# A change to a kernel

A Trainium2 kernel in Tile. Each change is traced through the code before it is run; then its result is given, and at the end why.

## The inputs

From the reference program:

~~~python
D_MODEL = 1024
BATCH = 1
SEQ = 2048
DEPTH = 1
CHUNK = 64
N_MIXERS = 2
N_RWKV = (DEPTH + N_MIXERS - 1) // N_MIXERS
N_GLA = DEPTH // N_MIXERS
D_FF = 4 * D_MODEL
NORM_EPS = 1e-5
RWKV_HEAD = 64
RWKV_HEADS = D_MODEL // RWKV_HEAD
N_SHIFT_MIX = 6
DECAY_LORA = max(32, int(round(1.8 * D_MODEL ** 0.5 / 32)) * 32)
A_LORA = max(32, int(round(1.8 * D_MODEL ** 0.5 / 32)) * 32)
GATE_LORA = max(32, int(round(0.6 * D_MODEL ** 0.8 / 32)) * 32)
GN_EPS = 1e-5 * RWKV_HEAD
GLA_HEADS = 4
GLA_QK = D_MODEL // 2
GLA_V = D_MODEL
GLA_DK = GLA_QK // GLA_HEADS
GLA_DV = GLA_V // GLA_HEADS
GLA_GATE_LORA = 16
GLA_GATE_NORMALIZER = 16.0
GLA_IN = 2 * GLA_QK + 2 * GLA_V + GLA_GATE_LORA
kernel_name = "rwkv7_gla_interleaved_hybrid"
_drawn_inputs = setup_inputs
def setup_inputs(seed: int = 0) -> dict:
    key = jax.random.key(seed)
    ks = jax.random.split(key, 32)
    f32 = jnp.float32
    def nrm(k, shape, scale):
        return jax.random.normal(k, shape, f32) * scale
    D = D_MODEL
    return {
        "x": nrm(ks[0], (BATCH, SEQ, D), 1.0),
        "norm_mix_g": 1.0 + nrm(ks[1], (DEPTH, D), 0.02),
        "norm_ffn_g": 1.0 + nrm(ks[2], (DEPTH, D), 0.02),
        "mlp_up": nrm(ks[3], (DEPTH, D, D_FF), D ** -0.5),
        "mlp_down": nrm(ks[4], (DEPTH, D_FF, D), D_FF ** -0.5),
        "rwkv_mu": jax.random.uniform(ks[5], (N_RWKV, N_SHIFT_MIX, D), f32),
        "rwkv_w_rkv": nrm(ks[6], (N_RWKV, 3, D, D), D ** -0.5),
        "rwkv_w0": nrm(ks[7], (N_RWKV, D), 1.0),
        "rwkv_w1": nrm(ks[8], (N_RWKV, D, DECAY_LORA), D ** -0.5),
        "rwkv_w2": nrm(ks[9], (N_RWKV, DECAY_LORA, D), 0.1 * DECAY_LORA ** -0.5),
        "rwkv_a0": nrm(ks[10], (N_RWKV, D), 0.1),
        "rwkv_a1": nrm(ks[11], (N_RWKV, D, A_LORA), D ** -0.5),
        "rwkv_a2": nrm(ks[12], (N_RWKV, A_LORA, D), 0.1 * A_LORA ** -0.5),
        "rwkv_g1": nrm(ks[13], (N_RWKV, D, GATE_LORA), D ** -0.5),
        "rwkv_g2": nrm(ks[14], (N_RWKV, GATE_LORA, D), GATE_LORA ** -0.5),
        "rwkv_k_k": 0.85 + nrm(ks[15], (N_RWKV, D), 0.02),
        "rwkv_k_a": 1.0 + nrm(ks[16], (N_RWKV, D), 0.02),
        "rwkv_r_k": nrm(ks[17], (N_RWKV, RWKV_HEADS, RWKV_HEAD), 0.1),
        "rwkv_lnx_w": 1.0 + nrm(ks[18], (N_RWKV, D), 0.02),
        "rwkv_lnx_b": nrm(ks[19], (N_RWKV, D), 0.02),
        "rwkv_w_o": nrm(ks[20], (N_RWKV, D, D), D ** -0.5),
        "gla_w_in": nrm(ks[21], (N_GLA, D, GLA_IN), D ** -0.5),
        "gla_w_gk2": nrm(ks[22], (N_GLA, GLA_GATE_LORA, GLA_QK), GLA_GATE_LORA ** -0.5),
        "gla_b_gk2": nrm(ks[23], (N_GLA, GLA_QK), 0.1),
        "gla_gnorm_g": 1.0 + nrm(ks[24], (N_GLA, GLA_DV), 0.02),
        "gla_w_o": nrm(ks[25], (N_GLA, GLA_V, D), GLA_V ** -0.5),
        "final_g": 1.0 + nrm(ks[26], (D,), 0.02),
    }
def setup_inputs(seed=0):
    import zlib
    import numpy as np
    out = dict(_drawn_inputs(seed))
    spreads = {}
    factors = {'norm_ffn_g': 9.527,
     'rwkv_w1': 8.0,
     'rwkv_w2': 8.0,
     'rwkv_k_k': 200.0,
     'rwkv_k_a': 5.045,
     'rwkv_lnx_w': 43.894,
     'rwkv_lnx_b': 40.767,
     'final_g': 22.292}
    for name, (base, spread) in spreads.items():
        noise = np.random.default_rng([zlib.crc32(name.encode()), seed]).standard_normal(out[name].shape)
        drawn = base * np.exp(spread * noise) if base else spread * noise
        out[name] = __import__('jax').numpy.asarray(drawn.astype(out[name].dtype))
    for name, factor in factors.items():
        out[name] = (out[name] * factor).astype(out[name].dtype)
    return out
~~~

## The kernel

This version passes the check below. Parts that the changes do not touch are left out, as marked.

~~~python
import math
from contextlib import ExitStack, nullcontext
import concourse.bass as bass
import concourse.tile as tile
from concourse import mybir
from concourse.masks import make_identity
from concourse._compat import with_exitstack
F32 = mybir.dt.float32
F32R = mybir.dt.float32r
AF = mybir.ActivationFunctionType
ALU = mybir.AluOpType
AX = mybir.AxisListType
PSUM = bass.MemoryType.PSUM
DRAM = bass.MemoryType.DRAM
P = 128
T = 2048
D = 1024
KT = D // P
FT = 4 * D // P
NH = 16
TB = 512
NB = T // TB
WIN = 128
NWB = TB // WIN
CH = 32
NC = WIN // CH
KAPPA = math.exp(-0.5)
SHIFT = KAPPA * WIN / 2
NORM_EPS = 1e-5
GN_EPS = 1e-5 * 64
(V_G, V_MR, V_MK, V_MV, V_MW, V_MA, V_MG, V_W0, V_A0, V_KK, V_KA, V_RK, V_FFN, V_FIN) = range(14)
@with_exitstack
def trunk(ctx: ExitStack, tc, xt, vecs, lnw, lnb, wr, wk, wv, w1a1, w2, a2,
          g1m, g1t, g2m, g2t, wo, up, down, outT):
    nc = tc.nc
    const = ctx.enter_context(tc.tile_pool(name="const", bufs=1))
    dram = ctx.enter_context(tc.tile_pool(name="dram", bufs=1, space=DRAM))
    ident = const.tile([P, P], F32, tag="ident", name="ident")
    make_identity(nc, ident)
    id4 = const.tile([P, 32], F32, tag="id4", name="id4")
    for q in range(4):
        nc.gpsimd.tensor_copy(id4[32 * q:32 * q + 32], ident[32 * q:32 * q + 32, 32 * q:32 * q + 32])
    vec = const.tile([P, 14, KT], F32, tag="vec", name="vec")
    nc.sync.dma_start(vec, vecs)
    d_ar = [dram.tile([NWB, P, KT, NC, 64], F32, tag=f"d_ar{i}", name=f"d_ar{i}") for i in range(NB)]
    d_bk = [dram.tile([NWB, P, KT, NC, 64], F32, tag=f"d_bk{i}", name=f"d_bk{i}") for i in range(NB)]
    d_ec = [dram.tile([P, KT, NWB], F32, tag=f"d_ec{i}", name=f"d_ec{i}") for i in range(NB)]
    d_v = [dram.tile([TB, 2, 512], F32, tag=f"d_v{i}", name=f"d_v{i}") for i in range(NB)]
    d_bon = [dram.tile([P, NWB, 16], F32, tag=f"d_bon{i}", name=f"d_bon{i}") for i in range(NB)]
    d_g = [dram.tile([TB, 2, 512], F32, tag=f"d_g{i}", name=f"d_g{i}") for i in range(NB)]
    d_hn = [dram.tile([P, KT, TB + 1], F32, tag=f"d_hn{i}", name=f"d_hn{i}") for i in range(NB)]
    class Env:
        def __init__(self, sb, ps, **k):
            self.sb, self.ps = sb, ps
            self.__dict__.update(k)
    def wload(e, src, name, rows=P, cols=512, dup=False, tag="w", pool=None):
        bufs = e.wb if tag == "w" else 2
        raw = e.sb.tile([P, 512], F32, tag="wraw", name=f"{name}_w", bufs=e.wr)
        if dup:
            nc.sync.dma_start(raw[0:rows, 0:cols], src)
            nc.sync.dma_start(raw[rows:2 * rows, 0:cols], src)
            rows = 2 * rows
        else:
            nc.sync.dma_start(raw[0:rows, 0:cols], src)
        hi = (pool or e.sb).tile([P, 512], F32R, tag=tag + "h", name=f"{name}_wh", bufs=bufs)
        lo = (pool or e.sb).tile([P, 512], F32R, tag=tag + "l", name=f"{name}_wl", bufs=bufs)
# ... lines 67 to 71 left out
    def wkept(e, src, key, name, keep):
        t = e.sb.tile([P, 2, 512], F32R, tag="w", name=f"{name}_wt", bufs=e.wb)
        if key in d_w:
            nc.sync.dma_start(t.bitcast(F32), d_w[key])
        else:
            raw = e.sb.tile([P, 512], F32, tag="wraw", name=f"{name}_w", bufs=e.wr)
# ... lines 78 to 82 left out
            if keep:
                d_w[key] = dram.tile([P, 2, 512], F32, tag=f"d_{key}", name=f"d_{key}")
                stores.append((d_w[key], t.bitcast(F32)))
        return t[:, 0, :], t[:, 1, :]
    def mm3(out, lhs, rhs, first, last):
        nc.tensor.matmul(out, lhs[0], rhs[0], start=first, stop=False)
        nc.tensor.matmul(out, lhs[0], rhs[1], start=False, stop=False)
        nc.tensor.matmul(out, lhs[1], rhs[0], start=False, stop=last)
    def split(e, src, name):
        hi = e.sb.tile([P, TB], F32R, tag="sh", name=f"{name}h", bufs=e.xb)
        lo = e.sb.tile([P, TB], F32R, tag="sl", name=f"{name}l", bufs=e.xb)
        nc.scalar.copy(hi, src)
        nc.vector.tensor_tensor(lo, src, hi, ALU.subtract)
        return hi, lo
    ones32 = const.tile([P, 33], F32, tag="ones32", name="ones32")
    nc.vector.memset(ones32[:, 0:32], 1.0)
    nc.vector.memset(ones32[:, 32:33], 1.0 / 32.0)
    def norm_sum(h, name, sb, ps, tag, tb, nb=1, late=False, stag="rb"):
        s = sb.tile([P, TB], F32, tag=stag, name=f"{name}c", bufs=1)
        if late:
            pss = ps.tile([P, TB], F32, tag=tag, name=f"{name}s", bufs=nb)
            for k in range(KT):
                sq = sb.tile([P, TB], F32, tag="t0", name=f"{name}q{k}", bufs=tb)
                nc.scalar.activation(sq, h[k], AF.Square)
                j = k % 4
                nc.tensor.matmul(pss[32 * j:32 * j + 32], ones32[:, 0:32], sq, start=(k < 4), stop=(k >= 4),
                                 skip_group_check=True, tile_position=(0, 32 * j))
            nc.scalar.copy(s, pss)
            return s, ones32[:, 32:33]
        else:
            nc.scalar.activation(s, h[0], AF.Square)
            for k in range(1, KT):
                sq = sb.tile([P, TB], F32, tag="t0", name=f"{name}q{k}", bufs=tb)
# ... lines 116 to 118 left out
    def norm_root(so, name, sb, ps, tag, nb=1):
        s, one = so
        pt = ps.tile([P, NWB], F32, tag=tag, name=f"{name}t", bufs=nb)
        for tt in range(NWB):
            nc.tensor.matmul(pt[:, tt:tt + 1], s[:, tt * P:tt * P + P], one, start=(tt == 0), stop=True, skip_group_check=True)
        rs = sb.tile([P, NWB], F32, tag="rs", name=f"{name}r", bufs=2)
        nc.vector.tensor_scalar(out=rs, in0=pt, scalar1=1.0 / D, scalar2=NORM_EPS, op0=ALU.mult, op1=ALU.add)
        nc.vector.reciprocal(rs, rs)
        nc.scalar.sqrt(rs, rs)
        return rs
    def norm_rows(rs, name, ps, tag, nb=1):
        pb = ps.tile([P, TB], F32, tag=tag, name=f"{name}b", bufs=nb)
        for tt in range(NWB):
            nc.tensor.matmul(pb[:, tt * P:tt * P + P], rs[:, tt:tt + 1].to_broadcast((P, P)), ident,
                             start=(tt == 0), stop=True, skip_group_check=True)
        return pb
    def norm(h, name, sb, ps, tag, tb, nb=1, late=False, stag="rb"):
        return norm_rows(norm_root(norm_sum(h, name, sb, ps, tag, tb, nb, late, stag), name, sb, ps, tag, nb), name, ps, tag, nb)
    ommu = const.tile([P, 6, KT], F32, tag="ommu", name="ommu")
    nc.vector.tensor_scalar(out=ommu, in0=vec[:, V_MR:V_MR + 6, :], scalar1=-1.0, scalar2=1.0, op0=ALU.mult, op1=ALU.add)
    def mixed(e, hk, vmu, name, parts=True):
        res = []
        for k in range(KT):
            h = hk(k)
            if parts:
                x32 = e.sb.tile([P, TB], F32, tag="t0", name=f"{name}_{k}", bufs=e.tb)
            elif e.xw:
                x32 = e.sb.tile([P, TB], F32, tag="x32", name=f"{name}_{k}", bufs=e.xw)
            else:
                if k == 0:
                    xall = e.sb.tile([P, KT, TB + 1], F32, tag="hn", name=f"{name}_all")
                x32 = xall[:, k, 0:TB]
            nc.scalar.activation(x32, h[:, 1:TB + 1], AF.Copy, scale=ommu[:, vmu - V_MR, k:k + 1])
            nc.vector.scalar_tensor_tensor(x32, h[:, 0:TB], vec[:, vmu, k:k + 1], x32, ALU.mult, ALU.add)
            res.append(split(e, x32, f"{name}_{k}") if parts else x32)
        return res
    def wraw(e, src, name, cols=512):
        w = e.sb.tile([P, 512], F32, tag="wraw", name=name, bufs=e.wr)
        nc.sync.dma_start(w[:, 0:cols], src)
        return w
    def reload_hn(e, i, name):
        def hk(k):
            h = e.sb.tile([P, TB + 1], F32, tag="xs", name=f"{name}{i}_{k}", bufs=e.xs)
            nc.sync.dma_start(h, d_hn[i][:, k, :])
            return h
        return hk
    def v_proj(e, i, hk, parts=True):
        xs_ = mixed(e, hk, V_MV, f"xv{i}", parts)
        for par in range(2):
            pv = [e.ps.tile([P, 512], F32, tag="mm", name=f"pv{i}_{par}_{tt}", bufs=e.mm) for tt in range(NWB)]
            for k in range(KT):
                w = (wload if parts else wraw)(e, wv[par, k], f"v{i}_{par}_{k}")
                for tt in range(NWB):
                    c = slice(tt * P, tt * P + P)
                    if parts:
                        mm3(pv[tt], (xs_[k][0][:, c], xs_[k][1][:, c]), w, k == 0, k == KT - 1)
                    else:
                        nc.tensor.matmul(pv[tt], xs_[k][:, c], w, start=(k == 0), stop=(k == KT - 1))
                yield
            for tt in range(NWB):
                vs = e.sb.tile([P, TB + 1], F32, tag="xs" if parts and tt % 2 else "vs", name=f"vs{i}_{par}_{tt}", bufs=2)[:, 0:512]
                nc.scalar.copy(vs, pv[tt])
                nc.gpsimd.dma_start(d_v[i][tt * P:tt * P + P, par, :], vs)
    def g_proj(e, i, hk):
        xs_ = mixed(e, hk, V_MG, f"xg{i}", False)
        pt = e.ps.tile([P, TB], F32, tag="mm", name=f"pt{i}", bufs=e.mm)
        w = wraw(e, g1t, f"g1t{i}", cols=256)
        for k in range(KT):
            j = k % 4
            nc.tensor.matmul(pt[32 * j:32 * j + 32], w[:, k * 32:k * 32 + 32], xs_[k], start=(k < 4), stop=(k >= 4),
                             skip_group_check=True, tile_position=(0, 32 * j))
        ts = e.sb.tile([P, TB], F32, tag="t0", name=f"ts{i}", bufs=e.tb)
        nc.scalar.copy(ts, pt)
        yield
        pg = e.ps.tile([P, TB], F32, tag="mm", name=f"pg{i}", bufs=e.mm)
        for hf in range(2):
            w = wraw(e, g1m[hf], f"g1{i}_{hf}")
            for kk in range(4):
                k = hf * 4 + kk
                nc.tensor.matmul(pg, w[:, kk * P:kk * P + P], xs_[k], start=(k == 0), stop=(k == KT - 1))
        pt = e.ps.tile([P, TB], F32, tag="mm", name=f"pu{i}", bufs=e.mm)
        nc.tensor.matmul(pt[0:32], id4, ts, start=True, stop=True)
        yield
        s32 = e.sb.tile([P, TB], F32, tag="t0", name=f"sg{i}", bufs=e.tb)
        nc.scalar.activation(s32, pg, AF.Sigmoid)
        G = split(e, s32, f"sg{i}")
        t32 = e.sb.tile([P, TB], F32, tag="t0", name=f"st{i}", bufs=e.tb)
        nc.scalar.activation(t32[0:32], pt[0:32], AF.Sigmoid)
        G3 = e.sb.tile([P, TB], F32R, tag="G3", name=f"G3{i}")
        nc.scalar.copy(G3[0:32], t32[0:32])
        nc.vector.tensor_tensor(G3[32:64], t32[0:32], G3[0:32], ALU.subtract)
        nc.scalar.copy(G3[64:96], t32[0:32])
        for par in range(2):
            w = wload(e, g2m[par], f"g2{i}_{par}")
            raw = e.sb.tile([P, 512], F32, tag="wraw", name=f"g2t{i}_{par}", bufs=e.wr)
            for q in range(3):
                nc.sync.dma_start(raw[32 * q:32 * q + 32], g2t[par])
            w3 = e.sb.tile([P, 512], F32R, tag="wh", name=f"g23{i}_{par}", bufs=e.wb)
            nc.scalar.copy(w3[0:96], raw[0:96])
            nc.vector.tensor_tensor(w3[64:96], raw[64:96], w3[64:96], ALU.subtract)
            for tt in range(NWB):
                c = slice(tt * P, tt * P + P)
                pm = e.ps.tile([P, 512], F32, tag="mm", name=f"pm{i}_{par}_{tt}", bufs=e.mm)
                mm3(pm, (G[0][:, c], G[1][:, c]), w, True, False)
                nc.tensor.matmul(pm, G3[0:96, c], w3[0:96], start=False, stop=True)
                gs = e.sb.tile([P, TB + 1], F32, tag="vs", name=f"gs{i}_{par}_{tt}", bufs=2)[:, 0:512]
                nc.scalar.copy(gs, pm)
                nc.gpsimd.dma_start(d_g[i][tt * P:tt * P + P, par, :], gs)
            yield
    pm_, pe_ = ExitStack(), ExitStack()
    am = pm_.enter_context(tc.tile_pool(name="am", bufs=1, side="right"))
    psm = pm_.enter_context(tc.tile_pool(name="psm", bufs=1, space=PSUM, side="right"))
    ae = pe_.enter_context(tc.tile_pool(name="ae", bufs=1))
    pse = pe_.enter_context(tc.tile_pool(name="pse", bufs=1, space=PSUM))
    e = Env(am, psm, wb=3, wr=3, xb=10, tb=3, mm=4, xw=0, xs=2)
    hn = am.tile([P, KT, TB + 1], F32, tag="hn", name="hn")
    nc.gpsimd.memset(hn[:, :, 0:1], 0.0)
    kappa_b = ae.tile([P, 2], F32, tag="kappa_b", name="kappa_b")
    nc.gpsimd.memset(kappa_b[:, 0:1], SHIFT)
    nc.gpsimd.memset(kappa_b[:, 1:2], -SHIFT)
    half = ae.tile([P, 4, KT], F32, tag="half", name="half")
    for n, v in enumerate((V_KK, V_W0, V_A0, V_KA)):
        nc.vector.tensor_scalar_mul(half[:, n, :], vec[:, v, :], 0.5)
    omka = ae.tile([P, KT], F32, tag="omka", name="omka")
    nc.vector.tensor_scalar(out=omka, in0=half[:, 3, :], scalar1=-1.0, scalar2=1.0, op0=ALU.mult, op1=ALU.add)
    ones = ae.tile([P, WIN], F32, tag="ones", name="ones")
    nc.gpsimd.memset(ones, 1.0)
    selk = ae.tile([P, 2, 32], F32, tag="selk", name="selk")
# ... lines 247 to 250 left out
    selb = ae.tile([P, KT, P], F32R, tag="selb", name="selb")
    sel16 = ae.tile([P, 2, KT], F32, tag="sel16", name="sel16")
    selb32 = ae.tile([P, KT, 2, 64], F32, tag="ag", name="selb32")
# ... lines 254 to 263 left out
    cum = ae.tile([P, 4, NWB, WIN + 1], F32, tag="cum", name="cum")
# ... lines 265 to 267 left out
    def head(i):
        t0 = i * TB
        if i > 0:
            nc.vector.tensor_copy(hn[:, :, 0:1], hn[:, :, TB:TB + 1])
        xs = [hn[:, k, 1:TB + 1] for k in range(KT)]
        for k in range(KT):
            nc.sync.dma_start(xs[k], xt[k, :, t0:t0 + TB])
        psB = norm(xs, f"a{i}", am, psm, "mm", e.tb, e.mm, i == 0, "nsum")
        for k in range(KT):
            nc.vector.scalar_tensor_tensor(xs[k], xs[k], vec[:, V_G, k:k + 1], psB, ALU.mult, ALU.mult)
            yield k
        nc.gpsimd.dma_start(d_hn[i], hn)
    def lora(i):
        psL = psm.tile([P, TB], F32, tag="mm", name=f"psL{i}", bufs=e.mm)
        for hf in range(2):
            wl = am.tile([P, 512], F32, tag="wraw", name=f"wl{i}_{hf}", bufs=e.wr)
            nc.sync.dma_start(wl, w1a1[hf])
            wm = am.tile([P, 512], F32, tag="wsm", name=f"wm{i}_{hf}", bufs=1)
            ws = am.tile([P, 4, 2, 64], F32, tag="wsc", name=f"ws{i}_{hf}", bufs=1)
# ... lines 287 to 291 left out
            for kk in range(4):
                k = hf * 4 + kk
                nc.tensor.matmul(psL, wm[:, kk * P:kk * P + P], hn[:, k, 1:TB + 1], start=(k == 0), stop=False)
                nc.tensor.matmul(psL, ws[:, kk].rearrange("p a b -> p (a b)"), hn[:, k, 0:TB], start=False, stop=(k == KT - 1))
        tw = am.tile([P, TB], F32, tag="t0", name=f"tw{i}", bufs=e.tb)
        TW = ae.tile([P, TB], F32R, tag="TW", name=f"TW{i}", bufs=2)
        TA = ae.tile([P, TB], F32R, tag="TA", name=f"TA{i}", bufs=2)
# ... lines 299 to 304 left out
    RB = 8
    KB = 10
    def r_proj(i, then):
        rr = rks[i][0]
        xs_ = mixed(e, hn_of, V_MR, f"xr{i}")
        for m in range(KT):
            if m == AHEAD:
                then()
            pm = psm.tile([P, TB], F32, tag="mm", name=f"pr{i}_{m}", bufs=e.mm)
            for hf in range(2):
                w = wload(e, wr[m, hf], f"r{i}_{m}_{hf}")
                for kk in range(4):
                    k = hf * 4 + kk
                    mm3(pm, (w[0][:, kk * P:kk * P + P], w[1][:, kk * P:kk * P + P]), xs_[k], k == 0, k == KT - 1)
            rr.append(ae.tile([P, TB], F32, tag="rr", name=f"rr{i}_{m}", bufs=RB))
            nc.scalar.copy(rr[m], pm)
            yield
    def headsum(ps_, rows, half_):
        for j in range(4):
            nc.tensor.matmul(ps_[32 * j:32 * j + 32], selk[:, half_, :], rows[4 * half_ + j], start=(half_ == 0), stop=(half_ == 1),
                             skip_group_check=True, tile_position=(0, 32 * j))
    def k_proj(i, start=None):
        kr = []
        psN = pse.tile([P, TB], F32, tag="sumn", name=f"psN{i}", bufs=1)
        rks[i] = [[], kr, psN]
        sqs = []
        xs_ = mixed(e, (lambda k: (next(start), hn[:, k, :])[1]) if start else hn_of, V_MK, f"xk{i}")
        if start:
            run(start)
        for m in range(KT):
            pm = psm.tile([P, TB], F32, tag="mm", name=f"pk{i}_{m}", bufs=e.mm)
# ... lines 336 to 340 left out
            kr.append(ae.tile([P, TB], F32, tag="kr", name=f"kr{i}_{m}", bufs=KB))
            nc.scalar.copy(kr[m], pm)
            sqs.append(ae.tile([P, TB], F32, tag="sq", name=f"sq{i}_{m}", bufs=4))
# ... lines 344 to 347 left out
    def epilogue(i):
        rr, kr, psN = rks[i]
        TW, TA = tws[i]
        nn = ae.tile([P, TB], F32, tag="nn", name=f"nn{i}")
# ... lines 352 to 354 left out
        nh = ae.tile([P, TB], F32R, tag="nh", name=f"nh{i}")
        nl = ae.tile([P, TB], F32R, tag="nl", name=f"nl{i}")
# ... lines 357 to 359 left out
        ec = ae.tile([P, KT, NWB], F32, tag="ec", name=f"ec{i}")
        psO = pse.tile([P, TB], F32, tag="sumo", name=f"psO{i}", bufs=1)
        for hf in range(2):
            w2p = wload(e, w2[hf], f"w2{i}_{hf}", rows=64, dup=True, tag="w2", pool=ae)
            a2p = wload(e, a2[hf], f"a2{i}_{hf}", rows=64, dup=True, tag="w2", pool=ae)
            ag = ae.tile([P, 4, TB], F32, tag="ag", name=f"ag{i}_{hf}")
            for mm in range(4):
                m = hf * 4 + mm
                c = slice(mm * P, mm * P + P)
                pz = pse.tile([P, TB], F32, tag="ez", name=f"pz{i}_{m}", bufs=1)
                nc.tensor.matmul(pz, w2p[0][:, c], TW, start=True, stop=False)
                nc.tensor.matmul(pz, w2p[1][:, c], TW, start=False, stop=True)
                nc.scalar.activation(cum[:, mm, :, 1:WIN + 1], pz.rearrange("p (w t) -> p w t", w=NWB), AF.Tanh,
                                     scale=0.5, bias=half[:, 1, m:m + 1])
# ... lines 374 to 376 left out
                pq = pse.tile([P, TB], F32, tag="ez", name=f"pq{i}_{m}", bufs=1)
                nc.tensor.matmul(pq, a2p[0][:, c], TA, start=True, stop=False)
                nc.tensor.matmul(pq, a2p[1][:, c], TA, start=False, stop=True)
                nc.scalar.activation(ag[:, mm, :], pq, AF.Tanh, scale=0.5, bias=half[:, 2, m:m + 1])
            yield
            for mm in range(4):
                m = hf * 4 + mm
                ex = ae.tile([P, NWB, WIN + 1], F32, tag="ex", name=f"ex{i}_{m}")
                ei = ae.tile([P, NWB, WIN], F32, tag="ei", name=f"ei{i}_{m}")
# ... lines 386 to 388 left out
                pn = pse.tile([P, TB], F32, tag="bc", name=f"pn{i}_{m}")
                nc.tensor.matmul(pn, selb[:, m, :], nh, start=True, stop=False)
                nc.tensor.matmul(pn, selb[:, m, :], nl, start=False, stop=True)
                kkn = ae.tile([P, TB], F32, tag="kkn", name=f"kkn{i}_{m}", bufs=1)
                nc.vector.scalar_tensor_tensor(kkn, kr[m], half[:, 0, m:m + 1], pn, ALU.mult, ALU.mult)
                ar = ae.tile([P, NWB, NC, 64], F32, tag="arbk", name=f"ar{i}_{m}", bufs=3)
                bk = ae.tile([P, NWB, NC, 64], F32, tag="arbk", name=f"bk{i}_{m}", bufs=3)
                def v4(t):
                    return t.rearrange("p (w c t) -> p w c t", w=NWB, c=NC)
# ... lines 398 to 404 left out
                km = ae.tile([P, TB], F32, tag="km", name=f"km{i}_{m}", bufs=2)
# ... lines 406 to 415 left out
        so = ae.tile([P, TB], F32, tag="nn", name=f"so{i}")
        nc.scalar.copy(so, psO)
        pb = pse.tile([P, NWB, 16], F32, tag="bc", name=f"pb{i}")
        for tt in range(NWB):
            nc.tensor.matmul(pb[:, tt, :], so[:, tt * P:tt * P + P], sel16.rearrange("p a m -> p (a m)"),
                             start=(tt == 0), stop=True, skip_group_check=True)
        bon = ae.tile([P, NWB, 16], F32, tag="bon", name=f"bon{i}")
        nc.vector.tensor_copy(bon, pb)
        nc.gpsimd.dma_start(d_bon[i], bon)
        yield
    def run(g):
        for _ in g:
            pass
    def interleave(main, side, pattern):
        n = iter(pattern)
        for _ in main:
            for _ in range(next(n, 0)):
                next(side, None)
    def ahead(i):
        if i < NB:
            run(head(i))
            lora(i)
    AHEAD = 3
    PATR = (1, 1, 1, 1, 1, 1, 0, 0)
    PATK = (0, 1, 1, 1, 1, 1, 1, 0)
    PATV = (1, 1, 1, 1, 1, 1, 1, 1, 1, 1, 1, 1, 0, 0, 0, 0)
    def hn_of(k):
        return hn[:, k, :]
    start = head(0)
    g = k_proj(0, start)
    next(g)
    lora(0)
    run(g)
    run(v_proj(e, 0, hn_of))
    for i in range(NB - 1):
        side = epilogue(i)
        interleave(r_proj(i, lambda: ahead(i + 1)), side, PATR)
        interleave(k_proj(i + 1), side, PATK)
        run(side)
    side = epilogue(NB - 1)
    interleave(r_proj(NB - 1, lambda: None), side, PATR)
    interleave(v_proj(e, NB - 1, hn_of), side, PATV)
    run(side)
    run(g_proj(e, 0, reload_hn(e, 0, "g")))
    pe_.close()
    bq = ctx.enter_context(tc.tile_pool(name="bq", bufs=1))
    psb = ctx.enter_context(tc.tile_pool(name="psb", bufs=1, space=PSUM))
    lnwb = bq.tile([P, D], F32, tag="lnwb", name="lnwb")
    nc.sync.dma_start(lnwb, lnw.to_broadcast((P, D)))
    lnbb = bq.tile([P, D], F32, tag="lnbb", name="lnbb")
    nc.sync.dma_start(lnbb, lnb.to_broadcast((P, D)))
    mask = bq.tile([P, 64], F32, tag="mask", name="mask")
    nc.gpsimd.memset(mask, 1.0)
    for q in range(4):
        r = slice(32 * q, 32 * q + 32)
        nc.gpsimd.affine_select(out=mask[r, 0:32], in_=mask[r, 0:32], compare_op=ALU.is_gt, fill=0.0, base=0,
                                pattern=[[1, 32]], channel_multiplier=-1)
        nc.gpsimd.affine_select(out=mask[r, 32:64], in_=mask[r, 32:64], compare_op=ALU.is_ge, fill=0.0, base=0,
                                pattern=[[1, 32]], channel_multiplier=-1)
    for q in (0, 2):
        nc.gpsimd.memset(mask[32 * q:32 * q + 32, 0:32], 0.0)
    M = bq.tile([P, 32, 32], F32, tag="M", name="M")
    nc.gpsimd.memset(M, 0.0)
    NS = NC + 1
    suv = [[bq.tile([P, 8, 64], F32, tag=f"suv{a}{b}", name=f"suv{a}{b}") for b in range(2)] for a in range(NS)]
    for a in range(NS):
        for b in range(2):
            nc.vector.memset(suv[a][b], 0.0)
    NLS = 2
    ls0 = [bq.tile([P, 8, 64], F32, tag=f"ls0{b}", name=f"ls0{b}") for b in range(2)]
    ls1 = bq.tile([P, 8, 64], F32, tag="ls1", name="ls1")
    ls = [ls0, [ls1, ls1]]
    for b in range(2):
        r = slice(64 * b, 64 * b + 64)
        nc.vector.tensor_copy(ls0[b][r], ident[r, r].unsqueeze(1).to_broadcast((64, 8, 64)))
    xbd = bq.tile([P, 4, NC, P], F32, tag="xbd", name="xbd")
    nc.gpsimd.memset(xbd, 0.0)
    zts = {}
    made = {}
    EARLY = 10
    CB = 1
    HP3 = 0
    SLACK = 4
    SLACK2 = 2
    class Win:
        pass
    def b_pre(w, r, bp, ps, cfg):
        i, wd = divmod(w, NWB)
        Le = bp.tile([P, 8, NC, 64], F32, tag="Le", name=f"Le{w}", bufs=cfg["l"])
        Lo = bp.tile([P, 8, NC, 64], F32, tag="Lo", name=f"Lo{w}", bufs=cfg["l"])
        bk = bp.tile([P, 8, NC, 64], F32, tag="Bk", name=f"Bk{w}", bufs=cfg["l"])
        ec = bp.tile([P, KT], F32, tag="ecw", name=f"ecw{w}", bufs=cfg["l"])
        bon = bp.tile([P, 16], F32, tag="bonw", name=f"bonw{w}", bufs=2)
# ... lines 509 to 513 left out
        sy = bp.tile([P, 8, NC, 32], F32, tag="sys", name=f"sy{w}")
        for c in range(0, NC, 2):
            sct = ps.tile([P, 2, 2, 4, 64], F32, tag="st", name=f"sc{w}_{c}")
            sce, sco = sct[:, 0], sct[:, 1]
            for e2 in range(2):
                for k in range(4):
                    for (sc, L, rw, hf, cl) in ((sce, Le, 0, 0, 64), (sco, Lo, 64, 0, 0), (sce, Le, 0, 1, 0), (sco, Lo, 64, 1, 64)):
                        p, rr = 4 * hf + k, slice(rw, rw + 64)
                        nc.tensor.matmul(sc[cl:cl + 64, e2, k, :], bk[rr, p, c + e2, :], L[rr, p, c + e2, :],
                                         start=(e2 + k == 0), stop=True, skip_group_check=True, tile_position=(rw, cl))
            c2 = slice(c, c + 2)
            for n, sc in enumerate((sce, sco)):
                nc.scalar.copy(sy[0:96, 4 * n:4 * n + 4, c2, :].rearrange("s p c t -> s c p t"), sc[0:96, :, :, 0:32])
            for (sc, L, cl, hf, to) in ((sce, Le, 64, 0, 64), (sce, Le, 0, 1, 64), (sco, Lo, 0, 0, 0), (sco, Lo, 64, 1, 0)):
# ... lines 528 to 532 left out
    def b_solve(w, r, bp):
# ... lines 534 to 537 left out
        tmp = bp.tile([P, 256], F32, tag="tmp", name=f"tmp{w}")
# ... lines 539 to 546 left out
    def b_inv(w, bp):
        iv = bp.tile([P, 8, NC, 32], F32, tag="sys", name=f"iv{w}")
        nc.vector.transpose(iv[0:96].rearrange("s p c t -> s t (p c)"), M[0:96])
        for q in range(4):
            r = slice(32 * q, 32 * q + 32)
            src = slice(64 * (q // 2), 64 * (q // 2) + 32)
            hq = slice(4 * (q % 2), 4 * (q % 2) + 4)
            (nc.vector.tensor_copy if q % 2 else nc.scalar.copy)(xbd[r, :, :, r], iv[src, hq])
    def together(first, producers):
        for p in producers:
            tc.add_manual_dep(first.ins, p.ins.name,
                              mybir.DependencyInfo(mybir.DependencyClass.Sync, mybir.DependencyReason.DATA), reason="run")
    def b_chunk(w, c, r, bp, ps, cfg):
        i, wd = divmod(w, NWB)
        Le, Lo, bk, ec = r.Le, r.Lo, r.bk, r.ec
        n = w * NC + c
        S = suv[n % NS]
# ... lines 564 to 568 left out
        if c % 2 == 0:
            for hf in range(2):
                pb = ps.tile([P, 4, P], F32, tag="pre", name=f"pb{w}_{c}_{hf}", bufs=cfg["pre"])
# ... lines 572 to 578 left out
        pw = ps.tile([P, 4, 64], F32, tag="chain", name=f"pw{w}_{c}", bufs=CB)
        for k in range(4):
            for (L, Sx, q, p) in ((Le, S[0], 0, 4 + k), (Lo, S[1], 1, k), (Le, S[0], 2, k), (Lo, S[1], 3, 4 + k)):
                mm = nc.tensor.matmul(pw[32 * q:32 * q + 32, k, :], L[:, p, c, 0:32], Sx[:, p, :], start=(k == 0), stop=True,
                                      skip_group_check=True, tile_position=(0, 32 * q))
                if q == 0 and k == 0:
                    together(mm, made.pop("S", ()))
        ws = bp.tile([P, 4, 64], F32, tag="ws", name=f"ws{w}_{c}", bufs=2)
        nc.vector.tensor_copy(ws, pw)
        pu = ps.tile([P, 4, 64], F32, tag="chain", name=f"pu{w}_{c}", bufs=CB)
        for k in range(4):
            for cl in (0, 64):
                nc.tensor.matmul(pu[cl:cl + 64, k, :], xbd[:, k, c, cl:cl + 64], ws[:, k, :], start=(k == 0), stop=True,
                                 skip_group_check=True, tile_position=(0, cl))
        us_ = [nc.vector.tensor_copy(S[0][64:96, 0:4], pu[64:96]), nc.scalar.copy(S[1][0:32, 0:4], pu[32:64]),
               nc.vector.tensor_copy(S[0][64:96, 4:8], pu[0:32]), nc.scalar.copy(S[1][0:32, 4:8], pu[96:128])]
        if c == 0:
            r.st = ps.tile([P, 2, 8, 64], F32, tag="st", name=f"st{w}")
        for k in range(4):
            for par, hf, cl in ((0, 0, 0), (1, 0, 64), (0, 1, 64), (1, 1, 0)):
                p = 4 * hf + k
                r0 = 0 if c == 0 else 64 - 64 * par
                rw = slice(0, P) if c == 0 else slice(r0, r0 + 64)
                mm = nc.tensor.matmul(r.st[cl:cl + 64, par, k, :], lsc[par][rw, p, :], S[par][rw, p, :], start=(c == 0 and k == 0), stop=True,
                                      skip_group_check=True, tile_position=(r0, cl))
                if us_:
                    together(mm, us_)
                    us_ = None
        for par, hf, cl in ((0, 0, 0), (1, 0, 64), (0, 1, 64), (1, 1, 0)):
            rw = slice(64 * par, 64 * par + 64)
            ph = slice(4 * hf, 4 * hf + 4)
            src = r.st[cl:cl + 64, par, 0:4, :]
            if c == NC - 1:
                ev = nc.vector.tensor_tensor(Sn[par][rw, ph], src, ec[rw, ph].unsqueeze(2).to_broadcast((64, 4, 64)), ALU.mult)
            else:
                ev = nc.scalar.copy(Sn[par][rw, ph], src)
            made.setdefault("S", []).append(ev)
    def b_chain(w, r, bp, ps, cfg):
        for c in range(NC):
            with tc.high_priority(cfg["hp"]) if cfg["hp"] else nullcontext():
                b_chunk(w, c, r, bp, ps, cfg)
            yield
    def b_y(w, r, ps):
        yt = ps.tile([P, 2, 8, 64], F32, tag="st", name=f"y{w}")
        r.y = [yt[:, 0], yt[:, 1]]
        for par, L in ((0, r.Le), (1, r.Lo)):
            for p in range(8):
                for c in range(NC):
                    nc.tensor.matmul(r.y[par][32 * c:32 * c + 32, p, :], L[:, p, c, 32:64], suv[(w * NC + c) % NS][par][:, p, :],
                                     start=(p == 0), stop=True, skip_group_check=True, tile_position=(0, 32 * c))
    def b_fin(w, r, bp, ps, cfg):
        i, wd = divmod(w, NWB)
        bon = r.bon
        if wd == 0:
            zts[i] = [(bp if i % 2 else zq).tile([P, 4, TB], F32, tag=f"zh{i % 2}{q}", name=f"zt{i}_{q}") for q in range(2)]
        zt = zts[i]
        ycs = []
        for par, y in enumerate(r.y):
            vb = bp.tile([P, 8, 64], F32, tag="vb", name=f"vb{w}_{par}")
            gb = bp.tile([P, 8, 64], F32, tag="gb", name=f"gb{w}_{par}")
# ... lines 639 to 643 left out
            st = bp.tile([P, 2, 8], F32, tag="st", name=f"st{w}_{par}", bufs=2)
            nc.vector.tensor_reduce(st[:, 0, :], y, AX.X, ALU.add)
            nc.vector.tensor_scalar_mul(st[:, 0, :], st[:, 0, :], 1.0 / 64)
            yc = bp.tile([P, 8, 64], F32, tag="yc", name=f"yc{w}_{par}", bufs=cfg["yc"])
# ... lines 648 to 663 left out
            for pr, yc, _ in ycs:
                pz = ps.tile([P, 4, P], F32, tag=("pre", "chain")[pr], name=f"pz{w}_{pr}")
                ycf = yc.rearrange("p h v -> p (h v)")
                for k in range(4):
                    mm = nc.tensor.transpose(pz[:, k, :], ycf[:, k * P:k * P + P], ident)
                    if k == 0 and not pzs:
                        together(mm, [ycs[-1][2]])
                pzs.append(pz)
            for (pr, _, _), pz in zip(ycs, pzs):
                nc.scalar.copy(zt[pr][:, :, wd * WIN:wd * WIN + WIN], pz)
            ycs = []
    def stage_b(i, bp, ps, cfg):
        w0, w1 = i * NWB, (i + 1) * NWB
        r = Win()
        yield from b_pre(w0, r, bp, ps, cfg)
        yield from b_solve(w0, r, bp)
        for w in range(w0, w1):
            b_inv(w, bp)
            for _ in range(cfg["slack"]):
                yield
            nxt = Win()
            early = cfg["l"] > 1 and w + 1 < w1
            if early:
                yield from b_pre(w + 1, nxt, bp, ps, cfg)
            yield from b_chain(w, r, bp, ps, cfg)
            b_y(w, r, ps)
            yield from b_fin(w, r, bp, ps, cfg)
            if w + 1 < w1:
                if not early:
                    yield from b_pre(w + 1, nxt, bp, ps, cfg)
                yield from b_solve(w + 1, nxt, bp)
            r = nxt
    p0 = ExitStack()
    b0 = p0.enter_context(tc.tile_pool(name="b0", bufs=1))
    side = stage_b(0, b0, psb, dict(l=2, pre=1, hp=0, slack=SLACK2, yc=2, late=1))
    for _ in range(EARLY):
        next(side)
    pm_.close()
    zq = ctx.enter_context(tc.tile_pool(name="zq", bufs=1, side="right"))
    with ExitStack() as pf:
        fp = pf.enter_context(tc.tile_pool(name="fp", bufs=1, side="right"))
        psf = pf.enter_context(tc.tile_pool(name="psf", bufs=1, space=PSUM, side="right"))
        FILL = (("v", 1), ("g", 1), ("g", 2), ("g", 3), ("v", 2))
        VS = (None, False, False)
        e = Env(fp, psf, wb=2, wr=4 if True in VS else 6, xb=8 if True in VS else 1, tb=2, mm=4, xw=8 if True in VS else 16, xs=2)
        BU = 2.5
        acc = 0.0
        for f, i in FILL:
            for _ in (v_proj if f == "v" else g_proj)(e, i, reload_hn(e, i, f), *((VS[i],) if f == "v" else ())):
                acc += BU
                while acc >= 1.0:
                    acc -= 1.0
                    next(side, None)
        for _ in side:
            pass
    p0.close()
    bp = ctx.enter_context(tc.tile_pool(name="bp", bufs=1))
    cp = ctx.enter_context(tc.tile_pool(name="cp", bufs=1, side="right"))
    ps = ctx.enter_context(tc.tile_pool(name="cps", bufs=1, space=PSUM, side="right"))
    e = Env(cp, ps, wb=5, wr=3, xb=8)
    FG = 4
    UB = 5
    MM = 4
    def c_out(i):
        t0 = i * TB
        zt = zts[i]
        zs = [split(e, zt[k // 4][:, k % 4, :], f"z{i}_{k}") for k in range(KT)]
        hh = [(bp if i % 2 else zq).tile([P, 4, TB], F32, tag=f"zh{i % 2}{q}", name=f"h{i}_{q}") for q in range(2)]
        h = hs[i] = [hh[m // 4][:, m % 4, :] for m in range(KT)]
        for m in range(KT):
            po = ps.tile([P, TB], F32, tag="mm", name=f"po{i}_{m}", bufs=MM)
            for hf in range(2):
                w = wkept(e, wo[m, hf], "", f"o{i}_{m}_{hf}", False)
                for kk in range(4):
                    k = hf * 4 + kk
                    mm3(po, (w[0][:, kk * P:kk * P + P], w[1][:, kk * P:kk * P + P]), zs[k], k == 0, k == KT - 1)
            nc.sync.dma_start(h[m], xt[m, :, t0:t0 + TB])
            nc.vector.tensor_add(h[m], po, h[m])
            if i == 0 and m > 0:
                c_split(h, m - 1)
            yield
        if i == 0:
            c_split(h, KT - 1)
    def c_split(h, k):
        hi = cp.tile([P, TB], F32R, tag="sh", name=f"hn0_{k}h", bufs=e.xb)
        lo = cp.tile([P, TB], F32R, tag="sl", name=f"hn0_{k}l", bufs=e.xb)
        nc.scalar.activation(hi, h[k], AF.Copy, scale=vec[:, V_FFN, k:k + 1])
        nc.vector.scalar_tensor_tensor(lo, h[k], vec[:, V_FFN, k:k + 1], hi, ALU.mult, ALU.subtract)
        nss.setdefault(0, []).append((hi, lo))
    def c_norm(i):
        h = hs[i]
        rb = c_rows(i, norm_root(norm_sum(h, f"n{i}", cp, psb, "pre", 2), f"n{i}", cp, psb, "pre"), "n")
        ns = nss[i] = []
        for k in range(KT):
            n32 = cp.tile([P, TB], F32, tag="t0", name=f"hn{i}_{k}", bufs=2)
            nc.vector.scalar_tensor_tensor(n32, h[k], vec[:, V_FFN, k:k + 1], rb, ALU.mult, ALU.mult)
            ns.append(split(e, n32, f"hn{i}_{k}"))
    def c_rows(i, rs, nm):
        rb = cp.tile([P, TB], F32, tag="rb", name=f"{nm}B{i}")
        nc.scalar.copy(rb, norm_rows(rs, f"{nm}{i}", psb, "pre"))
        return rb
    def c_up(i, f):
        ns = nss[i]
        pu = ps.tile([P, TB], F32, tag="mm", name=f"pu{i}_{f}", bufs=MM)
# ... lines 768 to 778 left out
    def c_act(i, f, pu):
        rl = cp.tile([P, TB], F32, tag="rl", name=f"rl{i}_{f}", bufs=1)
        if i == 0:
            nc.vector.scalar_tensor_tensor(rl, pu, 0.0, rbs[i], ALU.max, ALU.mult)
        else:
            nc.scalar.activation(rl, pu, AF.Relu)
        nc.scalar.activation(rl, rl, AF.Square)
        uh = cp.tile([P, TB], F32R, tag="uh", name=f"uh{i}_{f}", bufs=UB)
        ul = cp.tile([P, TB], F32R, tag="ul", name=f"ul{i}_{f}", bufs=UB)
        nc.scalar.copy(uh, rl)
        nc.vector.tensor_tensor(ul, rl, uh, ALU.subtract)
        return uh, ul
    def c_down(i, g, mh, us):
        h = hs[i]
        ws_ = [wkept(e, down[g * FG + f, mh], f"d{g * FG + f}_{mh}", f"d{i}_{g}_{f}_{mh}", i == 1) for f in range(FG)]
        for mm in range(4):
            m = mh * 4 + mm
            pd = ps.tile([P, TB], F32, tag="mm", name=f"pd{i}_{g}_{m}", bufs=MM)
            for f in range(FG):
                mm3(pd, (ws_[f][0][:, mm * P:mm * P + P], ws_[f][1][:, mm * P:mm * P + P]), us[f], f == 0, f == FG - 1)
            nc.vector.tensor_add(h[m], h[m], pd)
    def c_sum(i):
        return norm_sum(hs[i], f"f{i}", cp, psb, "pre", 2, 1, i == NB - 1)
    def c_final(i, rs):
        h = hs[i]
        rb = c_rows(i, rs, "f")
        for k in range(KT):
            nc.vector.scalar_tensor_tensor(h[k], h[k], vec[:, V_FIN, k:k + 1], rb, ALU.mult, ALU.mult)
            (nc.sync if i == NB - 1 else nc.gpsimd).dma_start(outT[k, :, i * TB:i * TB + TB], h[k])
            if k % 2:
                yield
    hs, nss, rbs = {}, {}, {}
    def phase_c():
        yield from c_out(0)
        so, fin = None, iter(())
        for i in range(NB):
            us, pu = [], None
            for f in range(FG):
                if i == 0 and f == 0:
# ... lines 818 to 820 left out
                if i == 0 and f == 1:
                    pu1 = c_up(i, f)
                    us += [c_act(i, 0, pu), c_act(i, 1, pu1)]
                else:
                    us.append(c_act(i, f, c_up(i, f)))
                if f == 1 and i > 0:
# ... lines 827 to 830 left out
            for g in range(FT // FG):
                last = g + 1 == FT // FG
                nxt = [] if last else [c_act(i, g * FG + FG, c_up(i, g * FG + FG))]
                c_down(i, g, 0, us)
                next(fin, None)
                yield
                if last and i + 1 < NB:
                    yield "complete"
                    yield from c_out(i + 1)
                    c_norm(i + 1)
                    yield i + 2
                c_down(i, g, 1, us)
                next(fin, None)
                yield
                us = nxt
                if not last:
                    for f in range(1, FG):
                        us.append(c_act(i, g * FG + FG + f, c_up(i, g * FG + FG + f)))
                        yield
            so = c_sum(i)
        for _ in c_final(NB - 1, norm_root(so, f"f{NB - 1}", cp, psb, "pre")):
            pass
    cfg = dict(l=1, pre=1, hp=HP3, slack=SLACK, yc=2, late=2)
    FRAC = 0.93
    steps = NWB * (4 + 6 + NC + SLACK) + 4 * NWB
    spread = steps / (FRAC * (8 + 40))
    side = stage_b(1, bp, psb, cfg)
    acc = 0.0
    for step in phase_c():
        if step == "complete":
            for _ in side:
                pass
        elif step and step < NB:
            side = stage_b(step, bp, psb, cfg)
            spread = steps / (FRAC * 40)
            acc = 0.0
        acc += spread
        while acc >= 1.0:
            acc -= 1.0
            next(side, None)
def _layout(inp):
    import numpy as np
    def c(a):
        return np.ascontiguousarray(a)
# ... lines 875 to 881 left out
    def lhs(w):
        w = np.asarray(w)
        k, m = w.shape
        return c(w.reshape(2, k // 256, P, m // P, P).transpose(3, 0, 2, 1, 4).reshape(m // P, 2, P, k // 2))
# ... lines 886 to 889 left out
    return {
# ... lines 891 to 893 left out
        "lnb": c(np.asarray(inp["rwkv_lnx_b"])[0][eo].reshape(1, D)),
        "wr": lhs(wrkv[0]),
        "wk": lhs(wrkv[1]),
        "wv": c(wrkv[2][:, eo].reshape(KT, P, 2, 512).transpose(2, 0, 1, 3)),
# ... lines 898 to 908 left out
def kernel(**inputs):
    import numpy as np
    import concourse.bacc as bacc
    from concourse.bass_utils import run_bass_kernel_spmd
    nc = bacc.Bacc("TRN2", target_bir_lowering=False, num_devices=1)
    arrays, args = {}, []
    for name, a in _layout(inputs).items():
        arrays[f"in_{name}"] = a
        args.append(nc.dram_tensor(f"in_{name}", a.shape, mybir.dt.from_np(a.dtype), kind="ExternalInput").ap())
    args.append(nc.dram_tensor("out_0", (KT, P, T), F32, kind="ExternalOutput").ap())
# ... lines 919 to 924 left out
~~~

## The check

Each version is built for the chip and then run in the instruction-level simulator with its race detector on. The run must end, and the outputs must be finite and agree with the reference within bounds. A version can fail by a data race, a semaphore race, a deadlock, NaN or inf, wrong values, a read of memory that it has not written, or a refusal by the build. The simulator fills memory that was never written with NaN and refuses most reads of bytes that still belong to an earlier tile. Tile gives a tile its slot at its first write; tiles of one tag take their slots in the order in which the code first writes them, while other ready work may be reordered; a deadlock over slots is found when the kernel is built.

## Change 1, to the kernel above

~~~diff
--- before.py
+++ after.py
@@ -1,4 +1,5 @@
 import math
+from itertools import islice
 from contextlib import ExitStack, nullcontext
 import concourse.bass as bass
 import concourse.tile as tile
@@ -179,6 +180,8 @@
                 vs = e.sb.tile([P, TB + 1], F32, tag="xs" if parts and tt % 2 else "vs", name=f"vs{i}_{par}_{tt}", bufs=2)[:, 0:512]
                 nc.scalar.copy(vs, pv[tt])
                 nc.gpsimd.dma_start(d_v[i][tt * P:tt * P + P, par, :], vs)
+            if not parts:
+                yield
     def g_proj(e, i, hk):
         xs_ = mixed(e, hk, V_MG, f"xg{i}", False)
         pt = e.ps.tile([P, TB], F32, tag="mm", name=f"pt{i}", bufs=e.mm)
@@ -456,7 +459,6 @@
     interleave(r_proj(NB - 1, lambda: None), side, PATR)
     interleave(v_proj(e, NB - 1, hn_of), side, PATV)
     run(side)
-    run(g_proj(e, 0, reload_hn(e, 0, "g")))
     pe_.close()
     bq = ctx.enter_context(tc.tile_pool(name="bq", bufs=1))
     psb = ctx.enter_context(tc.tile_pool(name="psb", bufs=1, space=PSUM))
@@ -703,14 +705,18 @@
     with ExitStack() as pf:
         fp = pf.enter_context(tc.tile_pool(name="fp", bufs=1, side="right"))
         psf = pf.enter_context(tc.tile_pool(name="psf", bufs=1, space=PSUM, side="right"))
-        FILL = (("v", 1), ("g", 1), ("g", 2), ("g", 3), ("v", 2))
-        VS = (None, False, False)
-        e = Env(fp, psf, wb=2, wr=4 if True in VS else 6, xb=8 if True in VS else 1, tb=2, mm=4, xw=8 if True in VS else 16, xs=2)
-        BU = 2.5
+        e = Env(fp, psf, wb=2, wr=6, xb=1, tb=2, mm=4, xw=16, xs=2)
+        gens = {}
+        for i in range(NB):
+            gens["g", i] = g_proj(e, i, reload_hn(e, i, "g"))
+            if 0 < i < NB - 1:
+                gens["v", i] = v_proj(e, i, reload_hn(e, i, "v"), False)
+        FILL = (("v", 1), ("g", 0), ("v", 1), ("g", 1), ("g", 2), ("v", 2), ("g", 3), ("v", 2))
+        BU = 2.4
         acc = 0.0
-        for f, i in FILL:
-            for _ in (v_proj if f == "v" else g_proj)(e, i, reload_hn(e, i, f), *((VS[i],) if f == "v" else ())):
-                acc += BU
+        for n, key in enumerate(FILL):
+            for _ in islice(gens[key], KT + 1 if key[0] == "v" else None):
+                acc += BU if n > 1 else 0.75
                 while acc >= 1.0:
                     acc -= 1.0
                     next(side, None)
~~~

### Trace

1. Hunks in order.
 - Import: adds `islice`.
 - `v_proj`: adds one `yield` after each parity's four stores to `d_v[i]`, only when `parts` is false.
 - Phase A: removes `run(g_proj(e, 0, reload_hn(e, 0, "g")))`, which used `am`/`psm` tags `hn`, `xs`, `wraw`, `mm`, `vs` and wrote `d_g[0]`.
 - Fill phase: `Env` constants become literal (`wr=6, xb=1, xw=16`). A dictionary of generators is made. `FILL` now interleaves halves of `v_proj` with `g_proj`. The side rate is 0.75 for the first two entries and 2.4 after them.

2. Env constants. The old `VS = (None, False, False)` has no `True`, so the old expression gave `wr=6`, `xb=1`, `xw=16`. The new literals are the same, with `wb=2, tb=2, mm=4, xs=2` unchanged. Every tile requested from `fp` and `psf` has the old shapes, tags and bufs, so neither pool grows. `g_proj(0)` asks for the same tags that `g_proj(1)` already asked for there.

3. Names. `gens`, `key` and `n` are bound in `trunk`. Does rebinding `i` or `n` harm a closure? `reload_hn` returns `hk`, which holds its own parameter `i`. `lambda: ahead(i + 1)` was consumed inside its own loop. The `b_*`, `c_*` and `phase_c` functions have their own `i` and `n`. `e` is passed as an argument, and the new `e` is made before the generators. Nothing is bound late to a wrong value.

4. When do the generators emit? A generator's body runs only at its first `next`, so `mixed` and its DMA loads of `d_hn[i]` are emitted when the entry is reached, not in the dictionary loop. The source, `nc.gpsimd.dma_start(d_hn[i], hn)` in `head`, was emitted in phase A for i = 0..3. `d_hn[0]` is a DRAM tile and outlives `am`.

5. The split of `v_proj`. With `parts` false, parity 0 yields at k = 0..7 (8 yields). The `pv` copies and stores follow, and then the new yield makes 9. `islice(gen, KT + 1)` takes 9 items and does not pull a tenth, so it stops just after parity 0's stores. The second visit takes 8 yields plus the final one, again 9, with parity 1's four stores emitted before it. No code follows that last yield, so a generator left unexhausted drops nothing. Had the count been 8, the stores would have slipped to the next visit; it is 9. The `parts=True` calls never reach the new yield, so `PATV`'s 16 entries still match 2 × 8.

6. Coverage. `FILL` has v1 twice, v2 twice, and g0, g1, g2, g3 once each with stop `None`, so those four run to exhaustion. `d_v[0]` and `d_v[3]` are still written in phase A. All of `d_v[0..3]` and `d_g[0..3]` have writers.

7. Question: can v1 paused across g0 exhaust `x32` slots? v1 holds 8 of 16. g0 writes 8 more: 16 of 16. v1's second half allocates no `x32`. g1's eight first writes wait for slots whose last readers are the g0 or v1 matmuls, all emitted earlier. g2 likewise waits on earlier tiles. v2 then takes 8, g3 takes the other 8 freed by g2, and v2's second half reads its own 8. No wait points at a later instruction, so there is no slot cycle.

8. Other tags across the pause. At the pause the four `pv` tiles of parity 0 have been read by `nc.scalar.copy(vs, pv[tt])`, so `mm` (4 banks) is free for g0's `pt`, `pg`, `pu` and `pm`. Parity 1's `pv` tiles are first written after g0 ends. `wraw` tiles are consumed before each yield. `vs` tiles are consumed by their stores. `xs` tiles are finished with inside `mixed`. `sh`/`sl` with one buffer are used only by `g_proj`, one generator at a time. Nothing but `x32` is live over the pause.

9. The important question: does stage_b(0) read `d_g[0]` before g0 writes it? `b_fin` makes `gb` tiles, whose loads lie in omitted lines, presumably from `d_g[i]`. Tile tracks dependencies in emission order, so a read emitted before the write would get unwritten DRAM. The side's steps have to be counted.
 - `for _ in range(EARLY): next(side)` gives 10.
 - v1's first half: 9 yields × 0.75 = 6.75. g0 yields 1, 1 and one per parity, 4 in all. Its last store is emitted before yield 13, when 12 × 0.75 = 9 further steps have been taken. That is 19 steps before `d_g[0]` is complete. Yield 13 brings the sum to 9.75, with no new step.
 - From n = 2 the rate is 2.4, with all of `d_g[0]` already emitted.

10. Where step 19 lies. The yields of `b_pre` and `b_solve` are partly omitted. The printed estimate `NWB * (4 + 6 + NC + SLACK) + 4 * NWB` suggests 4 and 6, and `EARLY = 10` agrees with pre plus solve. With `l=2`, window 0 runs pre (4), solve (6), `slack=SLACK2` (2), pre of window 1 (4, since `early` is true) and `b_chain` (NC = 4): 20 yields. `b_y` and `b_fin` are first emitted on step 21. Step 19 ends at chunk c = 2. The margin is two steps. It would vanish only if two `b_pre` and one `b_solve` held at most 12 yields instead of 14; reading the constants in the other order gives 16. The printed lines therefore place the read after the write, although the yields themselves are not shown.

11. Ordering of that read on the chip. The Trainium skill's DMA page says two DMAs through the same engine are not ordered and that the completion semaphore is what orders them. `d_g[0]` is a Tile DRAM tile, so the read following the `gpsimd` store gets a tracked dependency and a wait. Emission order, settled in step 9, is enough.

12. Waits lost with the removed block. `pe_.close()` now comes sooner, and `am` and `psm` still live until `pm_.close()`. The removed g0 took the single `hn` slot for `xall`. The last readers of `hn` (`v_proj(NB-1)`) are still accessors of the pool, and the release at `pm_.close()` depends on them. `bq`, `psb` and `b0` tiles placed over `ae`/`pse` space depend on the epilogue's accesses, not on g0.

13. Values. g0 runs the same `g_proj` code with `parts` False in `mixed`, `id4` from `const`, and `g1t`, `g1m`, `g2m`, `g2t` from DRAM. With `xw=16` the `x32` tiles replace `xall`; the arithmetic is identical. Each `pv` group opens with `start=(k == 0)` in its own bank tile, and g0's groups sit in other tiles or begin afterwards, so no group's bits are cleared midway.

14. Tail: 2.4 replaces 2.5, and `for _ in side: pass` drains what remains before `p0.close()`. The rate change alters emission interleaving only, and the side uses `psb` and `b0`, apart from `psf` and `fp`.

15. Weighing. No operand changes, no pool grows and no slot cycle arises. The riskiest new access is window 0's read of `d_g[0]` in `b_fin`. It is closed by `acc += BU if n > 1 else 0.75`, which holds the side to 19 steps against the 21 at which that read appears to begin. The omitted yield counts are the remaining doubt. The forecast is a pass.

Verdict before the run: it passes the check (chance of passing: 87 in 100).

### Result

The version passed the check. It also gave the right result on a Trainium2 chip.

## Why change 1 passed

A near version produced NaN or inf:

~~~text
NonfiniteError: d_g0_92 has 65536 nan elements, 100%
~~~

From that version to this one:

~~~diff
--- before.py
+++ after.py
@@ -713,9 +713,9 @@
                 gens["v", i] = v_proj(e, i, reload_hn(e, i, "v"), False)
         FILL = (("v", 1), ("g", 0), ("v", 1), ("g", 1), ("g", 2), ("v", 2), ("g", 3), ("v", 2))
-        BU = 2.2
+        BU = 2.4
         acc = 0.0
-        for key in FILL:
+        for n, key in enumerate(FILL):
             for _ in islice(gens[key], KT + 1 if key[0] == "v" else None):
-                acc += BU
+                acc += BU if n > 1 else 0.75
                 while acc >= 1.0:
                     acc -= 1.0
~~~

The place most easily broken is window 0's load of `d_g[0]`. Phase A used to write it before the side began; now `g_proj(0)` writes it while `stage_b(0)` is being stepped. Tile orders a read after a write only if the write was emitted first.

`acc += BU if n > 1 else 0.75` keeps that order. The second parity's `d_g[0]` stores are emitted before yield 13 (9 from `v_proj`, 4 from `g_proj`). By then 12 × 0.75 = 9 side steps have run after the 10 of `EARLY`, 19 in all. If `b_pre` yields 4 times and `b_solve` 6 (left-out lines; the printed estimate suggests it), `b_fin` starts at step 21.

The near version used 2.2 throughout: at the end of `v_proj`'s first half 9 × 2.2 = 19.8 gives 19 steps, so the side stood at 29 before `g_proj(0)` had emitted anything. Its message names `d_g0`, 65536 elements, all NaN: 128 × 512, the size of one `gb` tile, read unwritten. Only the rates differ between the versions. The rule on emission order comes from the code and the message. The load line itself is not printed, so the reader is likely the `gb` load in `b_fin`.

The trace in hindsight. The forecast was right. Steps 9 and 10 decided it, and the recount agrees: 10 + 9 = 19 side steps before `d_g[0]` is complete, against 21 for `b_fin`.

Checked step by step, none is false.

Step 9 guessed that the `gb` loads read `d_g[i]` ("presumably"); the near version's message about `d_g0` supports it. Step 10 took the 4 and 6 yields from the printed estimate; the pass shows that the read comes late enough, but not the exact margin of two steps. The pass also settles the slot doubts of steps 7 and 8 and the nine-yield split of step 5.

To carry over. When a producer of a DRAM scratch tile moves into a loop that also steps a consumer generator, count the consumer steps emitted before the producer's last store, and compare them with the step at which the consumer first loads that tile.
